# A change to a kernel

A Trainium2 kernel in Tile. Each change is traced through the code before it is run; then its result is given, and at the end why.

## The inputs

From the reference program:

~~~python
D_MODEL = 2048
BATCH = 1
SEQ = 512
DEPTH = 1
DEC_BATCH = 8
DEC_SEQ = 4
PAST_LEN = 512
PAGE_SIZE = 128
POOL_WIDTH = D_MODEL // 2
POOL_WINDOWS = (2, 4, 8, 16)
POOL_GROUP = POOL_WIDTH // len(POOL_WINDOWS)
POOL_HIST = max(POOL_WINDOWS) - 1
N_HEADS = 16
HEAD_DIM = 64
N_KV_HEADS = 4
GROUP = N_HEADS // N_KV_HEADS
N_KV_SLOTS = 6
N_PAGED_SLOTS = 4
CMP_BLOCK = 32
SEL_BLOCK = 64
N_SELECT = 16
WINDOW = 512
FORCE_BONUS = 1.0e4
Q_BLOCK = 64
ATTN_SCALE = HEAD_DIM ** -0.5
N_BUCKETS = 32
MAX_DISTANCE = 128
D_FF = 5632
CONV_WIDTH = 3
N_BRANCHES = 2
EPS = 1e-6
Q_WIDTH = N_HEADS * HEAD_DIM
KV_WIDTH = N_KV_SLOTS * N_KV_HEADS * HEAD_DIM
SPLIT_SIZES = (POOL_WIDTH, Q_WIDTH, KV_WIDTH, 3 * N_HEADS, N_BRANCHES * D_MODEL)
IN_WIDTH = sum(SPLIT_SIZES)
kernel_name = 'hybrid_pool_nsa_convffn_decode_step'
~~~

The reference program's inputs, by name, type and shape:

~~~text
x_prompt: float32 [1, 512, 2048]
x_sample: float32 [8, 4, 2048]
cache_kv: float32 [1, 40, 128, 4, 4, 64]
page_table: int32 [8, 4]
state_kv_win: float32 [1, 8, 512, 2, 4, 64]
state_pool: float32 [1, 8, 15, 1024]
state_conv: float32 [1, 8, 2, 5632]
g_pre_mix: float32 [1, 2048]
w_in: float32 [1, 2048, 7728]
pe_cmp_k: float32 [1, 32, 64]
w1_cmp_k: float32 [1, 32, 64, 64]
w2_cmp_k: float32 [1, 64, 64]
pe_cmp_v: float32 [1, 32, 64]
w1_cmp_v: float32 [1, 32, 64, 64]
w2_cmp_v: float32 [1, 64, 64]
rel_bias: float32 [32, 16]
w_pool_grp: float32 [1, 4, 256, 256]
pool_scale: float32 [1, 1024]
w_pool_proj: float32 [1, 1024, 2048]
w_nsa_proj: float32 [1, 1024, 2048]
w_out: float32 [1, 2048, 2048]
g_post_mix: float32 [1, 2048]
g_pre_ffn: float32 [1, 2048]
w_up: float32 [1, 2048, 11264]
conv_w: float32 [1, 3, 5632]
conv_b: float32 [1, 5632]
w_down: float32 [1, 5632, 2048]
g_post_ffn: float32 [1, 2048]
~~~

## The kernel

This version passes the check below. Parts that the changes do not touch are left out, as marked.

~~~python
import math
from contextlib import ExitStack
import numpy as np
import concourse.bacc as bacc
import concourse.bass as bass
import concourse.tile as tile
from concourse import bass_utils, mybir
from concourse.bass import ds
from concourse._compat import with_exitstack
F32 = mybir.dt.float32
F32R = mybir.dt.float32r
I32 = mybir.dt.int32
AF = mybir.ActivationFunctionType
OP = mybir.AluOpType
AX = mybir.AxisListType
PSUM = bass.MemoryType.PSUM
DRAM = bass.MemoryType.DRAM
P = 128
D = 2048
KT = D // P
SEQ = 512
NB = 8
NS = 4
TOK = SEQ + NB * NS
H2 = TOK // 2
NH = 16
PAST = 512
PAGE = 128
NPG = PAST // PAGE
DFF = 5632
FT = DFF // P
EPS = 1e-6
NEG = -1.0e30
LSTRIP = 384
WINDOWS = (2, 4, 8, 16)
CHUNKS = [(0, 4), (4, 12), (12, 20), (20, 28), (28, 36), (36, 40), (40, 44)]
KH = KT // 2
M_KV, M_Q, M_NG, M_GA, M_GB, M_POOL = 0, 12, 20, 21, 37, 53
GATES = [(M_GA + i // 2) if i % 2 == 0 else (M_GB + i // 2) for i in range(32)]
BOTH = (0, 1)
NSPLIT = 8
WX0, WX1 = 6, 30
def kinner(mat, m, kts=None, halves=BOTH):
    kts = list(range(KT) if kts is None else kts)
    return [(tuple((mat, k, m) for k in kts[i:i + 8]), halves) for i in range(0, len(kts), 8)]
def kouter(mat, ms):
    return [(tuple((mat, k + i, m) for i in range(2) for m in ms), BOTH) for k in range(0, KT, 2)]
def grp(gs):
    return [(tuple(("grp%d" % g, k, m) for g in gs for m in range(2) for k in range(2)), BOTH)]
def plan():
# ... lines 51 to 69 left out
    for h in BOTH:
        for m in range(KT - NSPLIT, KT):
            u += kinner("out", m, halves=(h,))
    for j in range(0, FT, 2):
        u += [(quad(i, q), (0,)) for q in (0, 1) for i in (j, j + 1)]
    for j in range(FT):
        u += [(quad(j, q), (0,)) for q in ("s2", "s1", "s3", 3, "s4")]
    for a, b in CHUNKS:
# ... lines 78 to 80 left out
        else:
            for hs in (BOTH,) if b < FT else ((0,), (1,)):
                for m in range(0, KT, 2):
                    u += [(tuple(("dn", k, m + i) for i in range(2) for k in range(a, b)), hs)]
    return u
def quad(j, q):
    if isinstance(q, str):
        return tuple((q, k, j) for k in range(KH))
    return tuple(("up", q % 2 * KH + k, (FT if q < 2 else 0) + j) for k in range(KH))
def computed(b):
    return b[0][0][0] == "s"
def stored(units):
    return [b for b, _ in units if not computed(b)] + [quad(j, 2) for j in range(FT)]
def offsets(units):
    at, n = {}, 0
    for b in stored(units):
        if b not in at:
            at[b] = n
            n += len(b) * P * P
    return at, n
def bucket(dist):
    n = np.maximum(dist, 0)
    nf = np.maximum(n, 1).astype(np.float32)
    large = 16 + (np.log(nf / np.float32(16)) / np.float32(math.log(8.0)) * np.float32(16)).astype(np.int32)
    large = np.minimum(large, 31)
    return np.where(n < 16, n, large)
def onehot(dist):
    flat = dist.reshape(-1)
    o = np.zeros((33, flat.size), np.float32)
    b = bucket(flat)
    ok = flat >= 0
    idx = np.arange(flat.size)
    o[b[ok], idx[ok]] += 1.0
    o[31, idx[ok]] -= 1.0
    o[32, idx[~ok]] = 1.0
    return o
# ... lines 117 to 137 left out
MISC = (("c_id", P), ("c_bd", P), ("c_hm", 48), ("c_wm", 4), ("c_val", 1), ("c_cnt", 64), ("peX", 32),
        ("psc", 8))
class Weights:
    RAW, PARTS = 3, 3
    def __init__(self, nc, pool, dram, units):
        self.nc, self.pool, self.dram, self.units = nc, pool, dram, units
        self.i = self.nd = self.ns = 0
        self.raw, self.done = {}, {}
        self.ahead, self.depth = 1, 1
        self.off, _ = offsets(units)
        self.kept, self.again = {}, {}
        self.given, self.hooks = set(), {}
        self.whole = False
    def width(self, i):
        return len(self.units[i][0]) * P
    def load(self, n):
        while self.nd < min(n, len(self.units)):
            if self.nd in self.again or self.nd in self.given:
                self.nd += 1
                continue
            i = self.nd
            t = self.pool.tile([P, 1024], F32, name=f"wr{i}", tag="wraw", bufs=self.RAW)
            self.fetch(t, self.units[i][0])
            self.raw[i] = t
            self.nd += 1
    def fetch(self, t, blocks):
        w, o = len(blocks) * P, self.off[blocks]
        self.nc.sync.dma_start(t[:, :w], self.dram[o:o + P * w].rearrange("(p c) -> p c", c=w))
    def split(self, i, part):
        if i in self.again:
# ... lines 168 to 175 left out
        elif part == 0:
            self.load(i + 1)
            self.done[i] = (self.pool.tile([P, 1024], F32R, name=f"wh{i}", tag="whi", bufs=self.PARTS),
                            self.pool.tile([P, 1024], F32R, name=f"wl{i}", tag="wlo", bufs=self.PARTS))
        hi, lo = self.done[i]
        w = self.width(i)
        c = slice(0, w // 2) if part < 2 else slice(w // 2, w)
        raw = self.raw[i]
        if self.whole:
            c = slice(0, w)
        if self.whole and part in (1, 2):
            return
        if part % 2 == 0:
            self.nc.scalar.copy(hi[:, c], raw[:, c])
        else:
            self.nc.vector.tensor_tensor(lo[:, c], raw[:, c], hi.bitcast(F32)[:, c], OP.subtract)
        if part == 3:
            del self.raw[i]
            self.ns = i + 1
    def finish(self, i):
        while self.ns <= i:
            for part in range(4):
                self.split(self.ns, part)
    def get(self):
        i = self.i
        self.i += 1
        self.finish(i)
        for f in self.hooks.pop(i, ()):
            f()
        self.load(i + 1 + self.depth)
        return self.units[i] + self.done.pop(i)
    def progress(self, n, total):
        j = self.i - 1 + self.ahead
        if j >= len(self.units) or (j < self.ns):
            return
        at = [max(1, total // 8), 3 * total // 8, total // 2, 3 * total // 4]
        if n in at:
            part = at.index(n)
            if part == 0:
                self.finish(j - 1)
            self.split(j, part)
            if part == 3:
                self.load(self.i + 1 + self.depth)
@with_exitstack
def layer(ctx: ExitStack, tc: tile.TileContext, a: dict):
# ... lines 221 to 223 left out
    V, S, G, T = nc.vector, nc.scalar, nc.gpsimd, nc.tensor
    def pool(name, side=None, space=None, bufs=1):
        kw = dict(name=name, bufs=bufs)
        if side:
            kw["side"] = side
        if space:
            kw["space"] = space
        es = ExitStack()
        p = es.enter_context(tc.tile_pool(**kw))
        return p, es
# ... lines 234 to 237 left out
    psp, ps_es = pool("ps", space=PSUM)
    ws = Weights(nc, wp, a["wst"], plan())
    gains = cp.tile([P, 4, KT], F32, name="gains")
    r1 = cp.tile([P, TOK], F32, name="r1")
    ones = cp.tile([P, P], F32, name="ones")
    eps = cp.tile([P, 1], F32, name="eps")
    G.memset(ones, 1.0 / D)
    G.memset(eps, EPS)
    sg_d = dr.tile([32, P, TOK], F32, name="sg_d")
    strip_d = dr.tile([NH, P * LSTRIP], F32, name="strip_d")
    h1_d = dr.tile([P, KT, TOK], F32, name="h1_d")
    stash_d = dr.tile([FT, P, TOK], F32, name="stash_d")
    act_d = dr.tile([FT, P, TOK], F32, name="act_d")
    HS = (slice(0, H2), slice(H2, TOK))
    def split_of(hi, lo):
        return lambda mat, k, h: (hi[:, k, HS[h]], lo[:, k, HS[h]])
    bg = {"gen": None, "credit": 0.0, "rate": 0.0}
    deferred = []
    def tick(x=1.0):
        for d in deferred:
            d[0] -= x
        while deferred and deferred[0][0] <= 0:
            deferred.pop(0)[1]()
        if bg["gen"] is None:
            return
        bg["credit"] += bg["rate"] * x
        while bg["credit"] >= 1.0 and bg["gen"] is not None:
            bg["credit"] -= 1.0
            if next(bg["gen"], "end") == "end":
                bg["gen"] = None
    def drain():
        while bg["gen"] is not None:
            if next(bg["gen"], "end") == "end":
                bg["gen"] = None
        while deferred:
            deferred.pop(0)[1]()
    def later(n, fn):
        deferred.append([n, fn])
    def unit(psof, X, first, last, done=None, byk=False, skip=False):
        blocks, halves, hi, lo = ws.get()
        if byk:
            order = [(n, h) for n in range(len(blocks)) for h in halves]
        else:
            order, n = [], 0
            while n < len(blocks):
                e = n
                while e < len(blocks) and blocks[e][::2] == blocks[n][::2]:
                    e += 1
                order += [(j, h) for h in halves for j in range(n, e)]
                n = e
        for i, (n, h) in enumerate(order):
            mat, k, m = blocks[n]
            xh, xl = X(mat, k, h)
            ps = psof(mat, m)[h]
            wh, wl = hi[:, n * P:(n + 1) * P], lo[:, n * P:(n + 1) * P]
            T.matmul(ps, wh, xh, start=first(k), stop=False, skip_group_check=skip)
            T.matmul(ps, wh, xl, start=False, stop=False, skip_group_check=skip)
            T.matmul(ps, wl, xh, start=False, stop=last(k), skip_group_check=skip)
            ws.progress(i + 1, len(order))
            if done and last(k):
                done(m, h)
            tick(0.5)
    def pair(name, k):
        tag, n = (("g", 2), ("tr", 2), ("qk", 3))[k % 3]
        return [psp.tile([P, 512], F32, name=f"{name}_{h}", tag=tag, bufs=n)[:, :H2] for h in range(2)]
    def bank(name, k, h):
        t = psp.tile([P, 512], F32, name=name, tag=("g", "g", "tr", "tr")[k % 4], bufs=2)[:, :H2]
        return [t, None] if h == 0 else [None, t]
    def full(mat, m, ps, X, done=None):
        for _ in range(2):
            unit(lambda *_: ps, X, lambda k: k == 0, lambda k: k == KT - 1, done)
    def norm_factor(accums, out, name, refine=None):
        n = out.shape[-1]
        p = psp.tile([P, 512], F32, name=name, tag="o", bufs=1)[:, :n]
        for i, x in enumerate(accums):
            T.matmul(p, ones, x, start=(i == 0), stop=(i == len(accums) - 1))
        S.activation(out, p, AF.Sqrt, bias=eps)
# ... lines 315 to 323 left out
    uh = up.tile([P, KT, TOK], F32R, name="uh")
    ul = up.tile([P, KT, TOK], F32R, name="ul")
    U = split_of(uh, ul)
    qzp, qz_es = pool("qz", "right")
    qz = qzp.tile([P, 8, TOK], F32, name="qz")
    kzp, kz_es = pool("kz", "right")
    kz = kzp.tile([P, 4, TOK], F32, name="kz")
    VN = kzp.tile([P, 2, 4, 256], F32, name="VN")
    kcblk = kzp.tile([P, 2, 32], F32, name="kcblk")
    vcrep = kzp.tile([P, 2, P], F32, name="vcrep")
    gT = kzp.tile([P, 4, 48], F32, name="gT")
    cst = kzp.tile([P, NH, 28], F32, name="cst")
    s2p, s2_es = pool("s2", "right")
    knew = s2p.tile([P, 2, 64], F32, name="knew")
    vnew = s2p.tile([64, 256], F32, name="vnew")
    kcS = s2p.tile([P, 2, P], F32, name="kcS")
    vcS = s2p.tile([P, 256], F32, name="vcS")
    gTs = s2p.tile([32, 48], F32, name="gTs")
    ngz = s2p.tile([P, TOK], F32, name="ngz")
    strip_s = s2p.tile([P, 132], F32, name="strip_s")
    t1p, t1_es = pool("t1", "right")
    cz = t1p.tile([P, 4, TOK], F32, name="cz")
    vz = t1p.tile([P, 4, TOK], F32, name="vz")
# ... lines 347 to 349 left out
    acc = xp.tile([P, TOK], F32, name="acc")
    tmpn = xp.tile([P, H2], F32, name="tmpn")
    tmps = xp.tile([P, H2], F32, name="tmps")
    xt = {}
    def load_x(k):
        xt[k] = xp.tile([P, TOK], F32, name=f"x{k}", tag="x", bufs=6)
        nc.sync.dma_start(xt[k], a["xT"][:, k, :])
    def split_x(k):
        g = gains[:, 0, k:k + 1]
        S.activation(uh[:, k, :], xt[k], AF.Copy, bias=0.0, scale=g)
        V.scalar_tensor_tensor(ul[:, k, :], xt[k], g, uh.bitcast(F32)[:, k, :], OP.mult, OP.subtract)
    def square_x(k):
        if k == 0:
            S.activation(acc, xt[k], AF.Square)
        else:
            sq = xp.tile([P, TOK], F32, name=f"sq{k}", tag="sq", bufs=3)
            S.activation(sq, xt[k], AF.Square)
            G.tensor_tensor(acc, acc, sq, OP.add)
    const_tiles = {}
    def load_consts():
        misc = cp.tile([P, sum(w for _, w in MISC)], F32, name="misc")
        S.dma_start(misc, a["misc"])
        c0 = 0
        for n, w in MISC:
            const_tiles[n] = misc[:, c0:c0 + w]
            c0 += w
        for n, shp, dt_ in (("c_sel", [32, 4 * P], F32), ("ptab", [1, NB * NPG], I32)):
            const_tiles[n] = cp.tile(shp, dt_, name=n)
            S.dma_start(const_tiles[n], a[n])
    psA = {k: pair(f"st{k}", k) for k in range(3)}
    warm = psp.tile([P, 512], F32, name="warm", tag="o", bufs=1)
# ... lines 381 to 411 left out
    def dest_kv(m):
        slot, pr = m // 2, m % 2
        if slot < 2:
            return cz[:, slot * 2 + pr, :]
        if slot in (2, 4):
            return kz[:, (slot - 2) + pr, :]
        return vz[:, (slot - 3) + pr, :]
    def out_kv(m):
        if m < 8:
            nc.sync.dma_start(a["kvT"][m], dest_kv(m))
        else:
            nc.sync.dma_start(a["winT"][m - 8], dest_kv(m)[:, :SEQ])
    def evac_in(m, ps, h):
        sl = HS[h]
        if m < M_Q:
            V.tensor_tensor(dest_kv(m)[:, sl], ps[h], r1[:, sl], OP.mult)
            if h == 1:
                later(5, lambda: out_kv(m))
                ready["kv"] = m + 1
        elif m < M_NG:
            V.scalar_tensor_tensor(qz[:, m - M_Q, sl], ps[h], 0.125, r1[:, sl], OP.mult, OP.mult)
        else:
            V.tensor_tensor(ngz[:48, sl], ps[h][:48], r1[:48, sl], OP.mult)
            ready["ng"] = h == 1
    ready = {"kv": 0, "ng": False}
    def first_evac():
        for m in range(3):
            for h in range(2):
                evac_in(m, psA[m], h)
    xp_es.close()
    def wait(n):
        for _ in range(n):
            yield
    def bias_stage():
        bp, bes = pool("bias", "right")
        tb = bp.tile([33, NH], F32, name="tb")
        S.dma_start(tb[0:32, :], a["relb"])
        V.memset(tb[32:33, :], NEG)
        oh = cp.tile([P, TOK], F32, name="oh", tag="gz", bufs=2)[:33, :LSTRIP]
        S.dma_start(oh, a["c_oh"])
        def load_ohc(j):
            t = bp.tile([33, 4 * P], F32, name=f"ohc{j}", tag="ohc", bufs=1)
            S.dma_start(t, a["c_ohc"][:, j * P:(j + 4) * P])
            return t
        ohc = load_ohc(0)
        yield from wait(16)
        p = psp.tile([P, 512], F32, name="psb", tag="tr", bufs=2)
        T.matmul(p[:NH, :LSTRIP], tb, oh, start=True, stop=True)
        sb = cp.tile([P, TOK], F32, name="sb", tag="gz", bufs=2)[:NH, :LSTRIP]
# ... lines 461 to 467 left out
        pc = psp.tile([P, 512], F32, name="pscb", tag="tr", bufs=2)
# ... lines 469 to 481 left out
    def page(eng, i):
        return eng.value_load(const_tiles["ptab"][0:1, i:i + 1], min_val=0, max_val=a["cache"].shape[0] - 1)
    def compress_stage():
        wpool, wes = pool("cw", "right")
        w1s = [wpool.tile([P, 16, 64], F32, name=f"w1_{kv}") for kv in range(2)]
        w2s = [wpool.tile([P, P], F32, name=f"w2_{kv}") for kv in range(2)]
        rep = wpool.tile([P, 2, P], F32, name="rep")
# ... lines 489 to 496 left out
        def gather(kv, pr):
            X = wpool.tile([P, (NB + 1) * NPG + 1, 2, 64], F32, name=f"X{kv}{pr}", tag="X", bufs=1)
            c0 = (kv * 2 + pr) * P
            for b in range(NB):
                for g in range(NPG):
                    pg = page(G, b * NPG + g)
                    G.dma_start(X[:, b * NPG + g].rearrange("p r c -> p (r c)"),
                                a["cache"][ds(pg, 1)].rearrange("o p c -> p (o c)")[:, c0:c0 + P])
            return X
        X = gather(0, 0)
        yield from bias_stage()
        yield from wait(WX0)
        for kv in range(2):
            w1, w2 = w1s[kv], w2s[kv]
            peX = const_tiles["peX"]
            for pr in range(2):
                hid = wpool.tile([P, 144], F32, name=f"hid{kv}{pr}", tag="hid", bufs=2)
# ... lines 514 to 525 left out
                ps = psp.tile([P, 512], F32, name=f"cps{kv}{pr}", tag="o", bufs=1)
                XV = X.rearrange("p s r (n l) -> p s r n l", l=16)
# ... lines 528 to 535 left out
                if nx < 4:
                    X = gather(nx // 2, nx % 2)
                peb = wpool.tile([P, 1], F32, name=f"peb{kv}{pr}", tag="peb", bufs=2)
# ... lines 539 to 541 left out
                p2 = psp.tile([P, 512], F32, name=f"cp2{kv}{pr}", tag="tr", bufs=2)
# ... lines 543 to 548 left out
                else:
# ... lines 550 to 556 left out
                    p3 = psp.tile([P, 512], F32, name=f"cp3{pr}", tag="tr", bufs=2)
# ... lines 558 to 561 left out
    def natural_stage():
# ... lines 563 to 565 left out
        vt = np_.tile([P, 2, 64], F32, name="vt")
# ... lines 567 to 570 left out
        for s in range(2):
            for pr in range(2):
                p = psp.tile([P, 512], F32, name=f"vn{s}{pr}", tag="tr", bufs=2)
# ... lines 574 to 577 left out
        for pr in range(2):
            p = psp.tile([P, 512], F32, name=f"vw{pr}", tag="tr", bufs=2)
# ... lines 580 to 583 left out
    def gate_stage():
# ... lines 585 to 591 left out
        p = psp.tile([P, 512], F32, name="gtp", tag="tr", bufs=2)
# ... lines 593 to 596 left out
        p = psp.tile([P, 512], F32, name="gtp2", tag="tr", bufs=2)
# ... lines 598 to 601 left out
    def sample_stage():
        sp, ses = pool("smp", "right")
        def load_k(gi):
            ks = sp.tile([P, 2, 2, 512], F32, name=f"ks{gi}", tag="ks", bufs=1)
            kw = sp.tile([P, 2, 2, 512], F32, name=f"kw{gi}", tag="kw", bufs=1)
            nc.sync.dma_start(kw, a["kwT"][2 * gi:2 * gi + 2].rearrange("b p r k -> p b r k"))
            for b2 in range(2):
                for g in range(NPG):
                    pg = page(G, (gi * 2 + b2) * NPG + g)
                    src = a["cache"][ds(pg, 1)].rearrange("o p c -> p (o c)")
                    G.dma_start(ks[:, b2, :, g * PAGE:(g + 1) * PAGE], src[:, 512:768].rearrange("p (r k) -> p r k", r=2))
            return ks, kw
        def load_v(gi):
            vs = sp.tile([P, 2, 4, 256], F32, name=f"vs{gi}", tag="vs", bufs=1)
            vw = sp.tile([P, 2, 4, 256], F32, name=f"vw{gi}", tag="vw", bufs=1)
            nc.sync.dma_start(vw, a["vw"][2 * gi:2 * gi + 2].rearrange("b p t c -> p b t c"))
            for b2 in range(2):
                for g in range(NPG):
                    pg = page(G, (2 * gi + b2) * NPG + g)
                    src = a["cache"][ds(pg, 1)].rearrange("o p c -> p (o c)")
                    G.dma_start(vs[:, b2, g, :], src[:, 768:1024])
            return vs, vw
        def keep_k(gi, kw):
            for b2 in range(2):
                nc.sync.dma_start(a["okT"][2 * gi + b2][:, :, 0:508], kw[:, b2, :, 4:512])
        def keep_v(gi, vw):
            for b2 in range(2):
                b = 2 * gi + b2
                nc.sync.dma_start(a["ov"][b, 124:508].rearrange("(t p) c -> p t c", p=P), vw[:, b2, 1:4, :])
                nc.sync.dma_start(a["ov"][b, 0:124], vw[4:128, b2, 0, :])
        qS = sp.tile([P, NB, 2, 32], F32, name="qS")
        gS = sp.tile([P, 4, 3], F32, name="gS")
        bias = sp.tile([P, 4, 192], F32, name="biasS")
# ... lines 635 to 659 left out
        for gi in range(4):
            p = psp.tile([P, 512], F32, name=f"gs{gi}", tag="tr", bufs=2)
            T.matmul(p[:, :48], const_tiles["c_sel"][:, gi * P:(gi + 1) * P], gTs, start=True, stop=True)
            tmp = sp.tile([P, 48], F32, name=f"gst{gi}", tag="gst", bufs=2)
# ... lines 664 to 672 left out
        for gi in range(4):
            (ks, kw), (vs, vw) = nk, nv
            pA = [psp.tile([P, 512], F32, name=f"sA{gi}{i}", tag="qk", bufs=3) for i in range(2)]
            pC = psp.tile([P, 512], F32, name=f"sC{gi}", tag="o", bufs=1)
# ... lines 677 to 697 left out
            m = sp.tile([P, 16], F32, name=f"m{gi}", tag="m", bufs=2)
# ... lines 699 to 706 left out
            pt = sp.tile([P, 1216], F32, name=f"p{gi}", tag="p", bufs=1)
# ... lines 708 to 723 left out
            pT = sp.tile([P, 10, P], F32, name=f"pT{gi}", tag="pT", bufs=1)
            segs = [(0, 128), (128, 128), (256, 128), (384, 128), (576, 128), (704, 128), (832, 128), (960, 128), (1088, 128), (512, 64)]
            for s0 in (0, 4, 8):
                p = psp.tile([P, 512], F32, name=f"sT{gi}{s0}", tag="tr", bufs=2)
# ... lines 728 to 738 left out
            po = psp.tile([P, 512], F32, name=f"so{gi}", tag="o", bufs=1)
# ... lines 740 to 759 left out
            om = sp.tile([P, P], F32, name=f"om{gi}", tag="om", bufs=1)
# ... lines 761 to 763 left out
            p = psp.tile([P, 512], F32, name=f"oT{gi}", tag="tr", bufs=2)
# ... lines 765 to 773 left out
    def prompt_stage():
        pp, pes = pool("prm", "right")
        vstrip = strip_d[:, 127:127 + P * 383].rearrange("h (p c) -> h p c", c=383)
        for pr in range(2):
            hh, ll = {}, {}
            for br in range(2):
                h_ = hh[br] = pp.tile([P, 2, 512], F32R, name=f"hh{pr}{br}", tag=f"hh{br}", bufs=1)
                l_ = ll[br] = pp.tile([P, 2, 512], F32R, name=f"ll{pr}{br}", tag=f"ll{br}", bufs=1)
# ... lines 782 to 790 left out
            def prep(g):
                t = pr * 4 + g
                s_ = pp.tile([P, 2, 512], F32R, name=f"qs{t}", tag="qs", bufs=2)
# ... lines 794 to 801 left out
                b_ = pp.tile([P, 2, 256], F32, name=f"bs{t}", tag="bs", bufs=2)
                nc.sync.dma_start(b_, vstrip[2 * t:2 * t + 2, :, 0:256].rearrange("h p c -> p h c"))
                strips[g] = b_
            pc = psp.tile([P, 512], F32, name=f"pc{pr}", tag="tr", bufs=2)
# ... lines 806 to 810 left out
            sc = pp.tile([P, 4, 8, 16], F32, name=f"sc{pr}", tag="sc", bufs=1)
            sm = pp.tile([P, 3, 4, 8], F32, name=f"sm{pr}", tag="sm", bufs=1)
# ... lines 813 to 833 left out
            pct = psp.tile([P, 512], F32, name=f"pct{pr}", tag="tr", bufs=2)
            for qt in range(4):
                T.transpose(pct[:, qt * P:(qt + 1) * P], sc[:, qt].rearrange("p h n -> p (h n)"), ident)
            PcT = pp.tile([P, 512], F32, name=f"PcT{pr}", tag="PcT", bufs=1)
            S.copy(PcT, pct)
            yield
            def qk(i):
# ... lines 841 to 843 left out
                m = pp.tile([P, 6], F32, name=f"mm{pr}{i}", tag="mm", bufs=4)
                ps = []
                for par in range(2):
                    p = psp.tile([P, 512], F32, name=f"qk{pr}{i}{par}", tag="qk", bufs=3)
# ... lines 848 to 854 left out
            def soft(i):
                n = (units[i][2] + 1) * P
                ps, _, m = st[i]
                pt = pp.tile([P, 2, 512], F32, name=f"pt{pr}{i}", tag="pt", bufs=3)
                for par in range(2):
                    S.activation(pt[:, par, :n], ps[par][:, :n], AF.Exp, bias=m[:, par:par + 1], accum_out=m[:, 2 + par:3 + par])
                st[i][0] = pt
            def scale(i):
                g, br, qt = units[i]
                n = (qt + 1) * P
                pt, _, m = st[i]
                V.reciprocal(m[:, 2:4], m[:, 2:4])
                t = pr * 4 + g
                V.tensor_tensor(m[:, 4:6], m[:, 2:4], gT[:, qt, (br + 1) * 16 + 2 * t:(br + 1) * 16 + 2 * t + 2], OP.mult)
                for par in range(2):
                    V.tensor_scalar(pt[:, par, :n], pt[:, par, :n], m[:, 4 + par:5 + par], None, OP.mult)
            def tr(i, par):
                g, br, qt = units[i]
                n = (qt + 1) * P
                p = psp.tile([P, 512], F32, name=f"tr{pr}{i}{par}", tag="tr", bufs=2)
                for kt in range(qt + 1):
                    T.transpose(p[:, kt * P:(kt + 1) * P], st[i][0][:, par, kt * P:(kt + 1) * P], ident)
                o = pp.tile([P, 512], F32, name=f"pT{pr}{i}{par}", tag=f"pT{par}", bufs=2)
                if par == 0:
                    S.copy(o[:, :n], p[:, :n])
                else:
                    V.tensor_copy(o[:, :n], p[:, :n])
                st[i][1].append(o)
            def pv(i):
                g, br, qt = units[i]
                t = pr * 4 + g
                if br == 0 and qt == 0:
                    oacc[g] = psp.tile([P, 512], F32, name=f"oa{t}", tag="o", bufs=1)
# ... lines 888 to 922 left out
    def background():
        yield from compress_stage()
        yield from natural_stage()
        t1_es.close()
        yield from sample_stage()
        s2_es.close()
        yield from prompt_stage()
# ... lines 930 to 932 left out
    for m in range(3, 21):
        ps = pair(f"in{m}", 0) if m > 3 else [psp.tile([P, 512], F32, name=f"in3_{h}", tag=t, bufs=n)[:, :H2]
# ... lines 935 to 937 left out
    def gate_tile(i, ps, h):
        if h == 0:
            gz[i] = cp.tile([P, TOK], F32, name=f"gz{i}", tag="gz", bufs=2)
        z = gz[i]
        V.tensor_tensor(z[:, HS[h]], ps[h], r1[:, HS[h]], OP.mult)
        def rest():
            S.activation(z[:, HS[h]], z[:, HS[h]], AF.Tanh, scale=0.5)
            if h == 1:
                nc.sync.dma_start(sg_d[i], gz.pop(i))
        later(1.5, rest)
    bg["rate"] = 1.0
# ... lines 949 to 954 left out
    Ah = ap_.tile([P, 8, TOK], F32R, name="Ah")
    Al = ap_.tile([P, 8, TOK], F32R, name="Al")
    mp, mp_es = pool("mix", "right")
    pooled = {}
    XE = 15 + SEQ + NB * 19
    px = {}
    def mix(m, ps, h):
        if h == 0:
            x = px[m] = mp.tile([P, XE], F32, name=f"px{m}", tag="px", bufs=2)
            G.memset(x[:, 0:15], 0.0)
            V.tensor_tensor(x[:, 15:15 + H2], ps[0], r1[:, :H2], OP.mult)
            return
        g = m // 2
# ... lines 968 to 970 left out
        S.dma_start(xs[:, :, 0:15], a["sp"][:, m])
        V.tensor_tensor(x[:, 15 + H2:15 + SEQ], ps[1][:, :SEQ - H2], r1[:, H2:SEQ], OP.mult)
        V.tensor_tensor(xs[:, :, 15:19], ps[1][:, SEQ - H2:H2].rearrange("p (b k) -> p b k", k=4),
                        r1[:, SEQ:].rearrange("p (b k) -> p b k", k=4), OP.mult)
        nc.sync.dma_start(a["poolo"][m, :, 0:15], x[:, SEQ:SEQ + 15])
        nc.sync.dma_start(a["poolo"][m, :, 15:].rearrange("p (b k) -> p b k", k=15), xs[:, :, 4:19])
        cur = x
        sh = 1
        while sh < w:
            n = mp.tile([P, XE], F32, name=f"s{m}_{sh}", tag="s", bufs=2)
# ... lines 981 to 984 left out
        if m % 2 == 0:
            pooled[g] = (mp.tile([P, 2, TOK], F32R, name=f"plh{g}", tag="plh", bufs=3),
                         mp.tile([P, 2, TOK], F32R, name=f"pll{g}", tag="pll", bufs=3))
        later(13, lambda: mix_end(m, x, xs, cur))
    def mix_end(m, x, xs, cur):
        g = m // 2
        w = WINDOWS[g]
        o = mp.tile([P, TOK], F32, name=f"pl{m}", tag="pl", bufs=2)
# ... lines 993 to 996 left out
        V.scalar_tensor_tensor(o[:, SEQ:].rearrange("p (b k) -> p b k", k=4), cs[:, :, 15:19], 1.0 / w, xs[:, :, 15:19],
                               OP.mult, OP.subtract)
        ph, pl_ = pooled[g]
        S.copy(ph[:, m % 2, :], o)
        V.tensor_tensor(pl_[:, m % 2, :], o, ph.bitcast(F32)[:, m % 2, :], OP.subtract)
    def grp_unit(gs):
        pss, cur = {}, [None]
        def psof(mat, m):
            if (mat, m) not in pss:
                pss[mat, m] = pair(f"{mat}_{m}", len(pss) + 2)
            cur[0] = mat
            return pss[mat, m]
        def X(mat, k, h):
            ph, pl_ = pooled[int(mat[3:])]
            return ph[:, k, HS[h]], pl_[:, k, HS[h]]
        def done(m, h):
            o = int(cur[0][3:]) * 2 + m
            ps = pss[cur[0], m]
            sc_ = const_tiles["psc"][:, o:o + 1]
            S.activation(Ah[:, o, HS[h]], ps[h], AF.Copy, bias=0.0, scale=sc_)
            V.scalar_tensor_tensor(Al[:, o, HS[h]], ps[h], sc_, Ah.bitcast(F32)[:, o, HS[h]], OP.mult, OP.subtract)
# ... lines 1018 to 1031 left out
    mh = mgp.tile([P, KT, TOK], F32R, name="mh")
    ml = mgp.tile([P, KT, TOK], F32R, name="ml")
    op_, op_es = pool("osplit", "left")
    oh_ = op_.tile([P, 8, TOK], F32R, name="oh_")
    ol_ = op_.tile([P, 8, TOK], F32R, name="ol_")
    gp_, gp_es = pool("gload", "right")
    def split_o(t):
        S.copy(oh_[:, t, :], qz[:, t, :])
        V.tensor_tensor(ol_[:, t, :], qz[:, t, :], oh_.bitcast(F32)[:, t, :], OP.subtract)
    for t in range(8):
        later(1 + t * 1.9, lambda t=t: split_o(t))
    def load_gate(m):
        ga = cp.tile([P, TOK], F32, name=f"ga{m}", tag="gz", bufs=2)
        gb = gp_.tile([P, TOK], F32, name=f"gb{m}", tag="gb", bufs=2)
        S.dma_start(ga, sg_d[2 * m])
        S.dma_start(gb, sg_d[2 * m + 1])
        return ga, gb
    AX_, OX = split_of(Ah, Al), split_of(oh_, ol_)
    def merge(m, ga, gb):
        V.tensor_tensor(ga, ga, gb, OP.add)
        S.activation(mh[:, m, :], ga, AF.Copy, bias=0.0, scale=0.5)
        V.scalar_tensor_tensor(ml[:, m, :], ga, 0.5, mh.bitcast(F32)[:, m, :], OP.mult, OP.subtract)
# ... lines 1054 to 1074 left out
    vh0, vl0 = [v0p.tile([P, KT, H2], F32R, name=n) for n in ("vh0", "vl0")]
    mop, mo_es = pool("mo", "right")
    mo = mop.tile([P, KT, TOK], F32, name="mo")
    hp_, hp_es = pool("h1", "right")
    acc2 = hp_.tile([P, TOK], F32, name="acc2")
    acc3 = hp_.tile([P, TOK], F32, name="acc3")
    r2 = r1
    rm = hp_.tile([P, TOK], F32, name="rm")
    MX = split_of(mh, ml)
    def add_square(accum, src, first, pl_, name, tag="sq", bufs=2):
        if first:
            S.activation(accum, src, AF.Square)
        else:
            sq = pl_.tile([P, src.shape[-1]], F32, name=name, tag=tag, bufs=bufs)
            S.activation(sq, src, AF.Square)
            G.tensor_tensor(accum, accum, sq, OP.add)
    def h1_chain(h):
        sl = HS[h]
        xr, sq = {}, {}
        def load(k):
            xr[k] = hp_.tile([P, H2], F32, name=f"xr{h}_{k}", tag="xr", bufs=4)
            nc.sync.dma_start(xr[k], a["xT"][:, k, sl])
        for k in range(3):
            load(k)
# ... lines 1099 to 1101 left out
        for k in range(KT + 2):
# ... lines 1103 to 1108 left out
            if 1 <= k <= KT:
                j = k - 1
                t = mo[:, j, sl]
                sq[j] = acc3[:, sl] if j == 0 else hp_.tile([P, H2], F32, name=f"sqh{h}_{j}", tag="sqh", bufs=3)
                S.activation(sq[j], t, AF.Square)
                nc.sync.dma_start(h1_d[:, j, sl], t)
            if k > 2:
                G.tensor_tensor(acc3[:, sl], acc3[:, sl], sq.pop(k - 2), OP.add)
# ... lines 1117 to 1120 left out
        for k in range(KT + 1):
# ... lines 1122 to 1124 left out
            if h == 0:
                if k < KT:
                    S.copy(vh0[:, k, :], t)
                if k:
                    V.tensor_tensor(vl0[:, k - 1, :], mo[:, k - 1, sl], vh0.bitcast(F32)[:, k - 1, :], OP.subtract)
            yield
    forms = {}
    def form_stage():
# ... lines 1133 to 1135 left out
        for n in ("b22", "t1", "t2", "t3", "t4"):
            forms[n] = [tp.tile([P, KH, H2], F32R, name=n + p) for p in "hl"]
        def lo(n, i, t):
            V.tensor_tensor(forms[n][1][:, i, :], t, forms[n][0].bitcast(F32)[:, i, :], OP.subtract)
        for i in range(KH):
            b11, b12, b21, b22 = [mo[:, k, HS[h]] for k in (i, KH + i) for h in BOTH]
            hi = lambda n, t: S.copy(forms[n][0][:, i, :], t)
            V.tensor_tensor(b11, b12, b11, OP.subtract)
            hi("b22", b22)
# ... lines 1145 to 1156 left out
            yield
            hi("t4", b21)
            lo("t2", i, b22)
            yield
            lo("t4", i, b21)
            yield
        mo_es.close()
        ffn["fw"], ffn["fw_es"] = pool("quarters", "left")
    def mo_evac(m, ps, h):
        V.tensor_copy(mo[:, m, HS[h]], ps[h])
        add_square(acc2[:, HS[h]], mo[:, m, HS[h]], m == 0, hp_, f"sqm{m}_{h}")
    for m in range(KT - NSPLIT):
        ps = pair(f"wo{m}", m % 3)
        full("out", m, ps, MX, lambda m, h: mo_evac(m, ps, h))
    ws.whole = True
    for h in range(2):
        for m in range(KT - NSPLIT, KT):
# ... lines 1174 to 1178 left out
    mg_es.close()
    raws, ffn = {}, {}
    first_sum = ws.i + 2 * FT
    fs, fs_es = pool("fstart", "left")
    cw = fs.tile([P, FT, 4], F32, name="cw")
    S.dma_start(cw, a["cw"])
    ch = fs.tile([P, FT, NB, 2], F32, name="ch")
    S.dma_start(ch, a["sc"])
    co = fs.tile([P, FT, 18], F32, name="co")
    edge = fs.tile([P, FT, 2], F32, name="edge")
    def quarter(j, q, bufs=1):
        t = raws[j, q] = ffn["fw"].tile([P, 1024], F32, name=f"wq{q}_{j}", tag=f"q{q}", bufs=bufs)
        ws.fetch(t, quad(j, q))
    def weight_sum(j, n, x, y, op):
        t = raws[j, n] = ffn["fw"].tile([P, 1024], F32, name=f"w{n}_{j}", tag="sum", bufs=3)
        V.tensor_tensor(t, raws[j, x], raws[j, y], op)
    def hook(i, f):
        ws.hooks.setdefault(i, []).append(f)
    def give(j, b):
        def fetch():
            quarter(j, 2)
            quarter(j, 0)
        def fetch_last():
            quarter(j, 3, 2)
            ws.raw[b + 3] = raws[j, 3]
        def s1():
            weight_sum(j, "s1", 2, 3, OP.add)
            ws.raw[b + 1] = raws[j, "s1"]
        def s2():
            weight_sum(j, "s2", "s1", 0, OP.subtract)
            ws.raw[b] = raws[j, "s2"]
            quarter(j, 1)
        def s3():
            weight_sum(j, "s3", 0, 2, OP.subtract)
            ws.raw[b + 2] = raws[j, "s3"]
        def s4():
            weight_sum(j, "s4", 1, "s2", OP.subtract)
            ws.raw[b + 4] = raws[j, "s4"]
        for x, f in ((-6, fetch_last), (-5, fetch), (-3, s1), (-2, s2), (-1, s3), (1, s4)):
            hook(b + x, f)
        ws.given.update(range(b, b + 5))
    for j in range(FT):
        give(j, first_sum + 5 * j)
    bg["gen"], bg["rate"], bg["credit"] = form_stage(), 0.4, 1.0
    VX = lambda mat, k, h: (vh0[:, k, :], vl0[:, k, :])
    def first_conv(j, ps, st):
        c = st[:, HS[1]]
        S.activation(c, ps, AF.Identity, bias=cw[:, j, 3:4], scale=cw[:, j, 2:3])
        S.copy(edge[:, j, :], ps[:, H2 - 2:])
        def rest():
            V.scalar_tensor_tensor(c[:, 1:], ps[:, :H2 - 1], cw[:, j, 1:2], c[:, 1:], OP.mult, OP.add)
            V.scalar_tensor_tensor(c[:, 2:], ps[:, :H2 - 2], cw[:, j, 0:1], c[:, 2:], OP.mult, OP.add)
            S.activation(c, c, AF.Gelu_apprx_tanh)
        later(1, rest)
        later(3, lambda: nc.sync.dma_start(stash_d[j], st))
    for j in range(0, FT, 2):
        pa = [psp.tile([P, 512], F32, name=f"p1_{i}", tag=t, bufs=2)[:, :H2] for i, t in ((j, "g"), (j + 1, "tr"))]
        st = {}
        for q in range(2):
            for i in range(2):
                unit(lambda *_: [pa[i]], VX, lambda k: k == 0, lambda k: k % KH == KH - 1, skip=True)
                if q == 0:
                    st[i] = cp.tile([P, TOK], F32, name=f"st{j + i}", tag="gz", bufs=2)
                    S.copy(st[i][:, HS[0]], pa[i])
                else:
                    first_conv(j + i, pa[i], st[i])
    drain()
    v0_es.close()
    GE = 2 + SEQ - H2 + NB * 6
    gw, gw_es = pool("gate", "right")
    ge, stash = {}, {}
    def prefetch(j):
        stash[j] = cp.tile([P, TOK], F32, name=f"sl{j}", tag="gz", bufs=2)
        nc.sync.dma_start(stash[j], stash_d[j])
        g = ge[j] = gw.tile([P, GE], F32, name=f"ge{j}", tag="ge", bufs=2)
        S.copy(g[:, 0:2], edge[:, j, :])
        S.copy(g[:, 2 + SEQ - H2:].rearrange("p (b k) -> p b k", k=6)[:, :, 0:2], ch[:, j])
    def conv(j, val):
        g = ge.pop(j)
        o = SEQ - H2
        gs = g[:, 2 + o:].rearrange("p (b k) -> p b k", k=6)
        c = gw.tile([P, GE], F32, name=f"cv{j}", tag="cv", bufs=2)
        n = GE - 2
        def first():
            S.activation(c[:, :n], g[:, :n], AF.Identity, bias=cw[:, j, 3:4], scale=cw[:, j, 0:1])
            S.copy(co[:, j, 0:2], g[:, o:o + 2])
            S.copy(co[:, j, 2:].rearrange("p (b k) -> p b k", k=2), gs[:, :, 4:6])
        def rest():
            V.scalar_tensor_tensor(c[:, :n], g[:, 1:n + 1], cw[:, j, 1:2], c[:, :n], OP.mult, OP.add)
            V.scalar_tensor_tensor(c[:, :n], g[:, 2:n + 2], cw[:, j, 2:3], c[:, :n], OP.mult, OP.add)
            S.activation(c[:, :n], c[:, :n], AF.Gelu_apprx_tanh)
        def last():
            V.tensor_tensor(val[:, :o], val[:, :o], c[:, :o], OP.mult)
            V.tensor_tensor(val[:, o:].rearrange("p (b k) -> p b k", k=4),
                            val[:, o:].rearrange("p (b k) -> p b k", k=4),
                            c[:, 2 + o:].rearrange("p (b k) -> p b k", k=6)[:, :, 0:4], OP.mult)
            nc.sync.dma_start(act_d[j][:, HS[1]], val)
        later(0.4, first)
        later(1.6, rest)
        later(4.6, last)
    act = {}
    ap0, ap0_es = pool("act0", "right")
    def act_prep(j, pl_, tag, n):
        i = j % 2
        if i == 0:
            act[j] = [pl_.tile([P, 2, TOK], F32R, name=f"{t}{j}", tag=tag + t, bufs=n) for t in "hl"]
        else:
            act[j] = act[j - 1]
        raw = gw.tile([P, TOK], F32, name=f"ar{j}", tag="ar", bufs=2)
        nc.sync.dma_start(raw, act_d[j])
        yield
        yield
        hi, lo = act[j]
        S.copy(hi[:, i, :], raw)
        yield
        V.tensor_tensor(lo[:, i, :], raw, hi.bitcast(F32)[:, i, :], OP.subtract)
        yield
    def preps(c0, c1, pl_, tag, n):
        for j in range(c0, c1):
            yield from act_prep(j, pl_, tag, n)
    prefetch(0)
    for j in range(FT):
        pa, ph = [psp.tile([P, 512], F32, name=f"u{t}{j}", tag=t, bufs=2)[:, :H2] for t in ("g", "tr")]
        def product(ps, form, start):
            xh, xl = forms[form]
            unit(lambda *_: [ps], lambda mat, k, h: (xh[:, k % KH, :], xl[:, k % KH, :]),
                 lambda k: start and k % KH == 0, lambda k: k % KH == KH - 1, skip=True)
        st, g = stash.pop(j), ge[j]
        u = gw.tile([P, TOK], F32, name=f"us{j}", tag="us", bufs=2)
        u2, u3 = u[:, HS[0]], u[:, HS[1]]
        val = gw.tile([P, H2], F32, name=f"val{j}", tag="val", bufs=2)
        a1 = gw.tile([P, H2], F32, name=f"act{j}", tag="act", bufs=2)
        T.matmul(pa, ident, st[:, HS[0]], start=True, stop=False, skip_group_check=True)
        product(pa, "t2", False)
        S.copy(u2, pa)
        product(ph, "t1", True)
        product(pa, "t3", False)
        S.copy(u3, pa)
        V.tensor_tensor(val, u3, ph, OP.add)
        product(pa, "t4", False)
        V.tensor_tensor(a1, st[:, HS[1]], pa, OP.mult)
        nc.sync.dma_start(act_d[j][:, HS[0]], a1)
        if j + 1 < FT:
            prefetch(j + 1)
        product(ph, "b22", False)
        V.tensor_tensor(g[:, 2:2 + SEQ - H2], u2[:, :SEQ - H2], ph[:, :SEQ - H2], OP.add)
        V.tensor_tensor(g[:, 2 + SEQ - H2:].rearrange("p (b k) -> p b k", k=6)[:, :, 2:6],
                        u2[:, SEQ - H2:].rearrange("p (b k) -> p b k", k=4),
                        ph[:, SEQ - H2:].rearrange("p (b k) -> p b k", k=4), OP.add)
        conv(j, val)
        if j == FT - 4:
            bg["gen"], bg["rate"], bg["credit"] = preps(*CHUNKS[0], ap0, "a0", 2), 0.3, 1.0
    drain()
    nc.sync.dma_start(a["convo"], co)
    ws.whole = False
    ffn["fw_es"].close()
    forms["es"].close()
    fs_es.close()
    yp, y_es = pool("y", "left")
    y = yp.tile([P, KT, TOK], F32, name="y")
    adp, ad_es = pool("acts", "left")
    cnt = [0]
    def nextpair(name):
        cnt[0] += 1
        return pair(name, cnt[0] % 3)
    sqf, hr = {}, {}
    def residual(h, i):
        tl = adp.tile([P, 2, TOK], F32R, name=f"hr{h}_{i}", tag="a" + "hl"[h], bufs=8)
        v = tl.bitcast(F32).rearrange("p k c -> p (k c)").rearrange("p (k c) -> p k c", k=4)
        nc.sync.dma_start(v, h1_d[:, 4 * i:4 * i + 4, HS[h]])
        hr[h, i] = v
    def final(h):
# ... lines 1351 to 1356 left out
        for k in range(KT):
            t = y[:, k, sl]
            E = G if h == 1 and k % 3 == 2 else V
# ... lines 1360 to 1363 left out
            E = G if h == 0 and k % 3 == 2 else E
            E.tensor_tensor(t, t, hr[h, k // 4][:, k % 4, :], OP.add)
            if k % 2:
                nc.sync.dma_start(a["yT"][:, k - 1:k + 1, sl], y[:, k - 1:k + 1, sl])
            yield
    DX = lambda mat, k, h: (act[k][0][:, k % 2, HS[h]], act[k][1][:, k % 2, HS[h]])
    for ci, (c0, c1) in enumerate(CHUNKS):
        first, last = (lambda k: k == c0), (lambda k: k == c1 - 1)
        if ci + 1 < len(CHUNKS):
            bg["gen"], bg["rate"], bg["credit"] = preps(*CHUNKS[ci + 1], adp, "a", 8), 0.6 if ci == 0 else 0.3, 1.0
            def done(m, h):
                if ci == 0:
                    S.copy(y[:, m, HS[h]], pss[m][h])
                else:
                    V.tensor_tensor(y[:, m, HS[h]], y[:, m, HS[h]], pss[m][h], OP.add)
# ... lines 1379 to 1387 left out
        accf = cp.tile([P, TOK], F32, name="accf", tag="gz", bufs=2)
        rf = cp.tile([P, TOK], F32, name="rf", tag="gz", bufs=2)
        for n in range(2, 8):
            i = ws.i + n
            ws.kept[i] = tuple(kp.tile([P, 1024], F32R, name=f"k{t}{n}") for t in "hl")
            ws.again[i + 8] = i
        for h in range(2):
            for m0 in range(0, KT, 2):
                pss = {m: bank(f"dn{h}_{m}", m, h) for m in (m0, m0 + 1)}
                def done(m, h):
                    V.tensor_tensor(y[:, m, HS[h]], y[:, m, HS[h]], pss[m][h], OP.add)
                    yh = y[:, m, HS[h]]
                    if m == 0:
                        S.activation(accf[:, HS[h]], yh, AF.Square)
                    else:
                        q = sqf[h, m] = kp.tile([P, H2], F32, name=f"sqf{m}_{h}", tag="sqf", bufs=4)
                        S.activation(q, yh, AF.Square)
                        if m < KT - 2:
                            G.tensor_tensor(accf[:, HS[h]], accf[:, HS[h]], q, OP.add)
                    if h == 1 and m < KT - 3:
                        S.activation(yh, yh, AF.Copy, bias=0.0, scale=gains[:, 3, m:m + 1])
# ... lines 1409 to 1424 left out
def host_inputs(i):
# ... lines 1426 to 1442 left out
    for b, at in off.items():
# ... lines 1444 to 1466 left out
    o["sp"] = np.ascontiguousarray(f["state_pool"][0].reshape(NB, 15, 8, P).transpose(3, 2, 0, 1))
    o["sc"] = np.ascontiguousarray(f["state_conv"][0].reshape(NB, 2, FT, P).transpose(3, 2, 0, 1))
    o["misc"] = np.ascontiguousarray(np.concatenate([o.pop(n) for n, _ in MISC], 1))
    cwb = np.concatenate([f["conv_w"][0], f["conv_b"]], 0)
    o["cw"] = np.ascontiguousarray(cwb.reshape(4, FT, P).transpose(2, 1, 0))
    return o
OUTS = {"yT": (P, KT, TOK), "kvT": (8, P, TOK), "winT": (4, P, SEQ), "okT": (NB, P, 2, 512), "ov": (NB, 512, 256),
        "poolo": (8, P, 135), "convo": (P, FT, 18)}
def build(ins, run=None):
    nc = bacc.Bacc("TRN2", target_bir_lowering=False, num_devices=1)
    aps = {n: nc.dram_tensor(n, v.shape, mybir.dt.from_np(v.dtype), kind="ExternalInput").ap() for n, v in ins.items()}
    for n, s in OUTS.items():
        aps[n] = nc.dram_tensor(n, s, F32, kind="ExternalOutput").ap()
    with tile.TileContext(nc) as tc:
        layer(tc, aps)
    return nc
# ... lines 1483 to 1500 left out
def kernel(**inputs):
    ins = host_inputs(inputs)
    nc = build(ins)
    res = bass_utils.run_bass_kernel_spmd(nc, [ins], core_ids=[0])
    r = res.results[0]
    return finish({n: np.asarray(r[n]).reshape(s) for n, s in OUTS.items()})
~~~

## The check

Each version is built for the chip and then run in the instruction-level simulator with its race detector on. The run must end, and the outputs must be finite and agree with the reference within bounds. A version can fail by a data race, a semaphore race, a deadlock, NaN or inf, wrong values, a read of memory that it has not written, or a refusal by the build. The simulator fills memory that was never written with NaN and refuses most reads of bytes that still belong to an earlier tile. Tile gives a tile its slot at its first write; tiles of one tag take their slots in the order in which the code first writes them, while other ready work may be reordered; a deadlock over slots is found when the kernel is built.

## Change 1, to the kernel above

~~~diff
--- before.py
+++ after.py
@@ -73,7 +73,7 @@
     for j in range(0, FT, 2):
         u += [(quad(i, q), (0,)) for q in (0, 1) for i in (j, j + 1)]
     for j in range(FT):
-        u += [(quad(j, q), (0,)) for q in ("s2", "s1", "s3", 3, "s4")]
+        u += [(quad(j, q), (0,)) for q in ("s2", "s1", "s3", "s4", 3)]
     for a, b in CHUNKS:
         if b - a == 8:
             for m in range(KT):
@@ -1200,21 +1200,21 @@
             quarter(j, 0)
         def fetch_last():
             quarter(j, 3, 2)
-            ws.raw[b + 3] = raws[j, 3]
+            ws.raw[b + 4] = raws[j, 3]
         def s1():
+            quarter(j, 1)
             weight_sum(j, "s1", 2, 3, OP.add)
             ws.raw[b + 1] = raws[j, "s1"]
         def s2():
             weight_sum(j, "s2", "s1", 0, OP.subtract)
             ws.raw[b] = raws[j, "s2"]
-            quarter(j, 1)
         def s3():
             weight_sum(j, "s3", 0, 2, OP.subtract)
             ws.raw[b + 2] = raws[j, "s3"]
         def s4():
             weight_sum(j, "s4", 1, "s2", OP.subtract)
-            ws.raw[b + 4] = raws[j, "s4"]
-        for x, f in ((-6, fetch_last), (-5, fetch), (-3, s1), (-2, s2), (-1, s3), (1, s4)):
+            ws.raw[b + 3] = raws[j, "s4"]
+        for x, f in ((-6, fetch_last), (-5, fetch), (-3, s1), (-2, s2), (-1, s3), (0, s4)):
             hook(b + x, f)
         ws.given.update(range(b, b + 5))
     for j in range(FT):
@@ -1304,27 +1304,26 @@
             unit(lambda *_: [ps], lambda mat, k, h: (xh[:, k % KH, :], xl[:, k % KH, :]),
                  lambda k: start and k % KH == 0, lambda k: k % KH == KH - 1, skip=True)
         st, g = stash.pop(j), ge[j]
-        u = gw.tile([P, TOK], F32, name=f"us{j}", tag="us", bufs=2)
-        u2, u3 = u[:, HS[0]], u[:, HS[1]]
+        u2 = gw.tile([P, H2], F32, name=f"us{j}", tag="us", bufs=2)
         val = gw.tile([P, H2], F32, name=f"val{j}", tag="val", bufs=2)
         a1 = gw.tile([P, H2], F32, name=f"act{j}", tag="act", bufs=2)
+        if j + 1 < FT:
+            prefetch(j + 1)
         T.matmul(pa, ident, st[:, HS[0]], start=True, stop=False, skip_group_check=True)
         product(pa, "t2", False)
         S.copy(u2, pa)
         product(ph, "t1", True)
+        S.copy(val, ph)
         product(pa, "t3", False)
-        S.copy(u3, pa)
-        V.tensor_tensor(val, u3, ph, OP.add)
-        product(pa, "t4", False)
-        V.tensor_tensor(a1, st[:, HS[1]], pa, OP.mult)
-        nc.sync.dma_start(act_d[j][:, HS[0]], a1)
-        if j + 1 < FT:
-            prefetch(j + 1)
+        V.tensor_tensor(val, val, pa, OP.add)
         product(ph, "b22", False)
         V.tensor_tensor(g[:, 2:2 + SEQ - H2], u2[:, :SEQ - H2], ph[:, :SEQ - H2], OP.add)
         V.tensor_tensor(g[:, 2 + SEQ - H2:].rearrange("p (b k) -> p b k", k=6)[:, :, 2:6],
                         u2[:, SEQ - H2:].rearrange("p (b k) -> p b k", k=4),
                         ph[:, SEQ - H2:].rearrange("p (b k) -> p b k", k=4), OP.add)
+        product(pa, "t4", False)
+        V.tensor_tensor(a1, st[:, HS[1]], pa, OP.mult)
+        nc.sync.dma_start(act_d[j][:, HS[0]], a1)
         conv(j, val)
         if j == FT - 4:
             bg["gen"], bg["rate"], bg["credit"] = preps(*CHUNKS[0], ap0, "a0", 2), 0.3, 1.0
~~~

### Trace

1. The hunks, in order.
 - `plan`: each five-unit group becomes `s2, s1, s3, s4, 3`; the last two swap.
 - `give`: `ws.raw` keys `b + 3` and `b + 4` swap; `quarter(j, 1)` (tag `q1`, one slot) moves from `s2` (unit b-2) to `s1` (b-3); `s4` (tag `sum`, three slots) moves from b+1 to b.
 - FFN loop: `us` shrinks from `[P, TOK]` to `[P, H2]`; `prefetch(j + 1)` (tags `gz` and `ge`, two slots each) moves to the top of the trip; `val` is filled by `S.copy(val, ph)` and then gets `pa` added; `b22` runs before `t4`.

2. Do form and weight still pair? Before, unit 4 (quarter 3) met `t4` on `pa`, and unit 5 (`s4`) met `b22` on `ph`. Now unit 4 is `s4` and the fourth product is `product(ph, "b22", False)`; unit 5 is quarter 3 and the fifth is `product(pa, "t4", False)`. The pairs and their banks are the same.

3. Are the sums the same? `pa` starts with the `ident` matmul, adds t2·s2, and is copied to `u2`. `ph` opens with t1·s1 and `val` takes it. `pa` adds t3·s3, and `V.tensor_tensor(val, val, pa, OP.add)` gives the former `u3 + ph`. Then `ph` adds b22·s4 and g receives `u2 + ph`; `pa` adds t4·quarter 3 and `a1` is the product with the stash. Each value is read after the same set of additions as before.

4. PSUM hazards. `S.copy(val, ph)` precedes the `b22` matmuls into `ph`, and the VectorE add of `pa` precedes the `t4` matmuls. The Trainium skill's PSUM page says two engines on one bank and quadrant at once collide; Tile derives the read-before-write edges between these accesses and emits the semaphores, so each evacuation ends before the next product. Each VectorE instruction here has one PSUM input. The opening `start=True` of each bank is unchanged, so later matmuls find set bits and accumulate.

5. Shapes. H2 = 272 and SEQ - H2 = 240. `u2[:, 240:]` has 32 columns, which is 8 by 4, as the rearrange asks. `u2` is now a 272-column tile and every index fits. Space falls.

6. Offsets. `stored` drops computed blocks, whose names start with "s", and keeps quarter 3. Swapping `s4` with 3 leaves the stored sequence alone. `host_inputs` is partly left out; its printed loop walks the same `off`.

7. Is `ws.raw` set before each split? `progress` splits unit `self.i`, the one after the unit running; with 8 blocks, `at` is 1, 3, 4, 6. Unit b+3 is therefore split during unit b+2; `s4` sets `ws.raw[b + 3]` at `get` of b, two units earlier. Unit b+4 is split during b+3, with its raw set at b-6. Unit b is split during b-1, set at b-2. Unit b+1 is split during b, set at b-3. Unit b+2 is split during b+1, set at b-1. None is late, on the first group or on j = 43.

8. `q1`. `quarter(j, 1)` is issued at b-3. Its slot's former reader is `s4` of j-1, at b-5, already traced. `s4(j)` reads `raws[j, 1]` at b. For j = 0 the pool `ffn["fw"]` is needed at b-6 already by `fetch_last`, so b-3 asks nothing earlier of it.

9. `q3`, two slots. Quarter 3 of j-2 is last read by the split of unit (b-10)+4 = b-6, traced during unit b-7. `fetch_last(j)` comes at `get(b-6)`, after `self.finish(i)`. The reader is traced first. `q2` and `q0` of j-1 are last read by `s3` at b-6, and `fetch` comes at b-5.

10. `sum`, three slots. At `get(b)` the live tiles are s1, s2 and s3 of j, and `s4` asks for a fourth. s2 is `s4`'s own operand and s3 waits for the split of b+2, so s1 must leave. Its remaining readers are the copy and subtract of the split of b+1, which the code writes during unit b, after `s4`. Is that a circle? The split of b+1 reads s1 and writes `wh`/`wl` of b+1, whose slots (three each) come from unit b-2 once its matmuls have run. None of these needs `s4`. Both `s4` and that subtract are VectorE work, but Tile may move ready work ahead of an instruction that waits for a slot, so the subtract goes first, s1 is released and `s4` follows. Its first use, the split of b+3, is two units later.

11. The following `sum` trips. s1 of j+1 at b+2 takes s2's slot (readers: split of b, and `s4`). s2 of j+1 at b+3 takes s3's slot (split of b+2, in unit b+1). s3 of j+1 at b+4 takes `s4`'s slot (split of b+3, in unit b+2). The only writes behind a later-coded reader are the `s4` ones, and each closes as in step 10. At j = 43 nothing follows.

12. `ge`, two slots, with the moved prefetch. In trip j = 1, `ge2` is written at the top while `ge0` and `ge1` are live. The reader of `ge0` is `first` of `conv(0)`, deferred by `later(0.4, first)`; it is emitted after the first `tick(0.5)` of the t2 product, hence after the `ge2` copies in the code. Both run on ScalarE. Does `first(0)` need `ge2`? It reads `ge0`, `cw`, and writes `co` and `cv0`. In a middle trip its `cv{j-1}` slot comes from `cv{j-3}`, whose `last` was emitted 4.6 ticks into trip j-2. There is no dependence on `ge{j+1}`, so `first` is ready work that passes the waiting copy, and the release of `ge{j-1}` includes that read. Stale bytes cannot be read.

13. `gz`. `sl{j+1}` takes the slot of `sl{j-1}`, last read by `a1` of j-1, in the previous trip. For j = 0, `sl1` takes a slot of the last `st` tiles, whose stores `drain()` has emitted. Both `stash` and `ge` entries of j are fetched before the `j + 1` ones are made, under distinct keys.

14. `val`, two slots: `val{j}` is first written after t1, about 8 ticks in; the older `val{j-2}` was stored by `last` in trip j-1. The total of ticks per trip, 20, is unchanged, and `conv(j, val)` still comes after the fifth product.

15. Weighing. The values, pairings and PSUM order hold. The riskiest new access is `s4`'s first write at `get(b)` into a full three-slot tag, with the `ge{j+1}` copy beside it. Both close because the readers they wait for depend on nothing behind them, and Tile may schedule those readers first. What remains is the chance that the builder handles that inversion worse than expected. The forecast is a pass.

Verdict before the run: it passes the check (chance of passing: 82 in 100).

### Result

The version deadlocked.

~~~text
DeadlockException: Deadlock detected!
Tile ge2_20870 (needed by I-20871, InstTensorCopy from kernel.py::1254) is waiting for a slot of tag 'ge' of pool 'gate' (bufs=2); all of that tag's slots are held by ge0_20685, ge1_20695.
If the tiles on a line above must be live at the same time, raise bufs= for their tag or give some of them another tag.
  line 1502, in kernel: nc = build(ins)
  line 1479, in build: with tile.TileContext(nc) as tc:
~~~

## Trying a fix

The message says that the first write of `ge2`, the `edge` copy in `prefetch(2)`, waits while `ge0` and `ge1` hold both slots of tag `ge`. The change moved `prefetch(j + 1)` to the top of the trip. In trip 1 it therefore precedes the last readers of `ge0`: `first` of `conv(0)`, deferred by 0.4, is emitted only at the first `tick(0.5)` of the t2 product. Step 12 saw this order but trusted reordering; `first`, on ScalarE too, is likely held behind `ge2`. The repair must code those readers before the prefetch; after the t2 product suffices and needs no third slot. `s4` at `b` is the same slip in tag `sum`: it precedes the split of b+1, which reads s1. At b+1 that split is done.

~~~diff
--- before.py
+++ after.py
@@ -1215,5 +1215,5 @@
             weight_sum(j, "s4", 1, "s2", OP.subtract)
             ws.raw[b + 3] = raws[j, "s4"]
-        for x, f in ((-6, fetch_last), (-5, fetch), (-3, s1), (-2, s2), (-1, s3), (0, s4)):
+        for x, f in ((-6, fetch_last), (-5, fetch), (-3, s1), (-2, s2), (-1, s3), (1, s4)):
             hook(b + x, f)
         ws.given.update(range(b, b + 5))
@@ -1308,9 +1308,9 @@
         val = gw.tile([P, H2], F32, name=f"val{j}", tag="val", bufs=2)
         a1 = gw.tile([P, H2], F32, name=f"act{j}", tag="act", bufs=2)
-        if j + 1 < FT:
-            prefetch(j + 1)
         T.matmul(pa, ident, st[:, HS[0]], start=True, stop=False, skip_group_check=True)
         product(pa, "t2", False)
         S.copy(u2, pa)
+        if j + 1 < FT:
+            prefetch(j + 1)
         product(ph, "t1", True)
         S.copy(val, ph)
~~~

The t2 product has eight ticks of 0.5, so `first` of the previous trip is emitted before `ge{j+1}` is written. `s4` at b+1 still sets `ws.raw[b + 3]` before its split, and `quarter(j + 1, 1)` comes at b+2, after `s4` has read `q1`. No tile grows, so space is unchanged. The remaining risk is another slot order hidden behind the first deadlock. A pass is expected. Chance of passing: 88 in 100.

The patched version passed the check.

The run confirms that with both hunks the build orders everything and the check passes; the patched version was not run on a chip. It cures the fault for the check and gives up one product of prefetch lead and the earlier `s4`. Neither hunk was tested alone. `rest` reads `ge0` too, against "the last readers of `ge0`: `first`"; the t2 product covers it. "`s4` at `b` is the same slip" is unproven: it guesses at `ahead`, printed only as 1. "must code those readers before" is too strong: a third slot for `ge` would also let `ge2` be written before them. The hold on `first` was not tested.

## Why change 1 failed

A tile that takes a used slot waits for the last use of the tile there, and the order of first writes in the code is kept. Reordering of other ready work does not promise that a deferred reader overtakes a first write that waits for its slot; the deadlock shows that here it did not.

`conv(j, val)` only queues its work, and no tick follows it in the trip. The old tile has two readers in that work: `first` on ScalarE, after 0.4, and `rest` on VectorE, after 1.6. At the top of the next trip neither has been traced. The message does not name which of them is blocked.

Before the change the prefetch came after `t4`, 4 × 8 × 0.5 = 16 ticks into the trip, past both readers. After the t2 product 8 × 0.5 = 4 ticks have passed, which is past both as well.

On a chip. The build stops while the instructions are being ordered, so no program exists and nothing reaches a chip.

The trace in hindsight. Step 12 stood at the fault and closed it with "`first` is ready work that passes the waiting copy". That overtaking was assumed. The step also named only `first` as reader of `ge0`; `rest` reads `g[:, 1:n + 1]` and `g[:, 2:n + 2]`. The step itself saw two live tiles and a third written before the readers in the code; against `bufs=2` that was reason to treat a deadlock as a real risk.

Step 15 repeats the assumption. Step 10 rests on it as well for `sum`. The patched version moves `s4` back to b+1 together with the prefetch, so its run does not show whether `s4` at b would have passed. The value of `ahead` at that point is not printed beyond its start of 1, and if it is larger, the split of b+1 may come before `get(b)`. Steps 7, 9 and 11 likewise place the splits one unit ahead, which the printed lines do not settle for this stretch. The 20 ticks per trip of step 14 recount correctly, 5 × 8 × 0.5, but the step did not ask where they fall relative to the moved prefetch.

To carry over. When the first write of a tile moves earlier in the code, list the tag's first writes and all reads in traced order, with those that `later` defers at the tick that emits them. If a new tile's write precedes the last reads of the tile whose slot it needs, do not count on the scheduler to reorder them.
